# A change to a kernel

A Trainium2 kernel in raw Bass. Each change is traced through the code before it is run; then its result is given, and at the end why.

## The inputs

From the reference program:

~~~python
D_MODEL = 1024
BATCH = 1
SEQ = 256
DEPTH = 1
MEM_LEN = 256
EPS = 1e-6
S5_WIDTH = 512
S5_GROUP = 16
S5_GROUPS = S5_WIDTH // S5_GROUP
S5_STATE = 64
SGU_WIDTH = 1024
SGU_HEADS = 8
SGU_HEAD_DIM = SGU_WIDTH // SGU_HEADS
CHUNK = 128
XATTN_HEADS = 4
XATTN_HEAD_DIM = D_MODEL // XATTN_HEADS
D_FF = ((8 * D_MODEL // 3 + 255) // 256) * 256
OFF_U = S5_WIDTH
OFF_V = OFF_U + SGU_WIDTH
OFF_GA = OFF_V + SGU_WIDTH
OFF_GB = OFF_GA + D_MODEL
IN_COLS = OFF_GB + D_MODEL
DEPTH_2 = 2
GRID_W = 64
CTX_LEN = 256
HEAD_DIM = 64
BRANCH_WIDTH = D_MODEL // 2
FOURIER_GROUP_DIM = 64
FOURIER_GROUPS = BRANCH_WIDTH // FOURIER_GROUP_DIM
CONV_WIDTH = BRANCH_WIDTH
CONV_KERNEL = 31
GQA_Q_HEADS = BRANCH_WIDTH // HEAD_DIM
GQA_GROUP = 4
GQA_KV_HEADS = GQA_Q_HEADS // GQA_GROUP
DIFF_QK_DIM = HEAD_DIM
DIFF_V_DIM = 2 * HEAD_DIM
DIFF_HEADS = BRANCH_WIDTH // DIFF_V_DIM
N_BRANCH = 4
FFN_HIDDEN = -(-8 * D_MODEL // (3 * 256)) * 256
ROPE_BASE = 10000.0
Q_BLOCK = 128
LN_EPS = 1e-5
def setup_inputs(seed=0):
    out = dict(first_inputs(seed))
    for name, value in second_inputs(seed + 1).items():
        if name != "x":
            out[name + "_2"] = value
    return out
def setup_inputs(seed=0):
    import zlib
    import numpy as np
    out = dict(_drawn_inputs(seed))
    spreads = {}
    factors = {'mix_norm_g': 4.762,
     's5_lam_re': 8.0,
     's5_lam_im': 3.506,
     's5_log_step': 3.547,
     's5_b_re': 4.925,
     's5_b_im': 4.935,
     's5_c_re': 4.946,
     's5_c_im': 4.872,
     'sgu_ln_g': 8.0,
     'sgu_ln_b': 8.0,
     'sgu_bias': 7.574,
     'xattn_norm_g': 8.0,
     'mem_norm_g': 8.0,
     'ffn_norm_g': 3.892,
     'norm_mix_2': 8.0,
     'conv_b_2': 8.0,
     'conv_ln_g_2': 8.0,
     'conv_ln_b_2': 8.0,
     'q_norm_2': 8.0,
     'k_norm_2': 8.0,
     'lam_q1_2': 4.222,
     'lam_k1_2': 3.076,
     'lam_q2_2': 3.802,
     'lam_k2_2': 5.47,
     'diff_norm_2': 8.0,
     'norm_ffn_2': 6.851,
     'final_norm_2': 2.904}
    for name, (base, spread) in spreads.items():
        noise = np.random.default_rng([zlib.crc32(name.encode()), seed]).standard_normal(out[name].shape)
        drawn = base * np.exp(spread * noise) if base else spread * noise
        out[name] = __import__('jax').numpy.asarray(drawn.astype(out[name].dtype))
    for name, factor in factors.items():
        out[name] = (out[name] * factor).astype(out[name].dtype)
    return out
~~~

## The kernel

This version passes the check below. Parts that the changes do not touch are left out, as marked.

~~~python
from contextlib import ExitStack
import concourse.bass as bass
from concourse import mybir
import numpy as np
F32 = mybir.dt.float32
F32R = mybir.dt.float32r
ALU = mybir.AluOpType
ACT = mybir.ActivationFunctionType
AX = mybir.AxisListType
P = 128
T = 256
D = 1024
DC = D // P
HALF = 512
HC = HALF // P
F = 2816
FC = F // P
# ... lines 18 to 24 left out
HEAD = 64
# ... lines 26 to 36 left out
    at = 0
# ... lines 38 to 58 left out
BANKS = {"proj0": ((0, 1), (2, 3)), "gate1": ((0,), (1,), (2,), (0,)), "proj1": ((1, 2), (0, 1)),
# ... lines 60 to 66 left out
    at, uses = 0, [0] * 4
# ... lines 68 to 95 left out
DENSE_AT = {x: i for i, x in enumerate([x for x in EARLY if x[0] != "ada"])}
# ... lines 97 to 114 left out
def build(nc, t, out, consts):
    ctx = ExitStack()
    with ctx:
        def sb(name, shape, dt=F32):
            return ctx.enter_context(nc.sbuf_tensor(name, shape, dt))
        def sem(name):
            return ctx.enter_context(nc.semaphore(name))
# ... lines 122 to 137 left out
        behind_n = sb("behind_n", [P, 208])
        over = ExitStack()
        with over:
            hx = over.enter_context(nc.sbuf_tensor("hx", [P, DC, T], F32))
            hc = over.enter_context(nc.sbuf_tensor("hc", [P, DC, T], F32))
# ... lines 143 to 146 left out
        with over:
            kv = over.enter_context(nc.sbuf_tensor("kv", [P, 5632], F32))
# ... lines 149 to 151 left out
        rope = sb("rope", [P, 2, T])
# ... lines 153 to 157 left out
        swap = sb("swap", [P, P])
        dup = sb("dup", [P, 2, P])
# ... lines 160 to 171 left out
        soft = sb("soft", [P, 4, 4])
        q_scale = behind_n[:, 0:16].rearrange("p (a h) -> p a h", a=2)
# ... lines 174 to 179 stand in the diff
            hid_rest = over.enter_context(nc.sbuf_tensor("hid_rest", [P, FC, T], F32R))
        over = ExitStack()
        with over:
            b_high = over.enter_context(nc.sbuf_tensor("b_high", [P, HC, T], F32R))
            again = ExitStack()
            with again:
                b_sq = again.enter_context(nc.sbuf_tensor("b_sq", [P, HC, T], F32))
            b_rest = over.enter_context(nc.sbuf_tensor("b_rest", [P, HC, T], F32R))
            again = ExitStack()
            with again:
                work = again.enter_context(nc.sbuf_tensor("work", [P, 9216], F32))
# ... lines 191 to 199 left out
        acc = work[:, 2176:3200].rearrange("p (c t) -> p c t", c=HC)
        qk = work[:, 3200:4480].rearrange("p (c t) -> p c t", c=HC + 1)
        dq = work[:, 4480:5504].rearrange("p (c t) -> p c t", c=HC)
        t1 = work[:, 5504:6784].rearrange("p (c t) -> p c t", c=HC + 1)
        t2 = work[:, 6784:8064].rearrange("p (c t) -> p c t", c=HC + 1)
        oT = work[:, 8064:9088].rearrange("p (c t) -> p c t", c=HC)
# ... lines 206 to 221 left out
        kdup = kv[:, 0:1024].rearrange("p (h t) -> p h t", h=2)
        vrow = kv[:, 1024:1536].rearrange("p (a n) -> p a n", a=4)
        kdT = kv[:, 1536:3584].rearrange("p (h t) -> p h t", h=HC)
# ... lines 225 to 231 left out
        def kind_of(key):
            return key if key == "mem" else key[2:]
# ... lines 234 to 262 left out
        L = ctx.enter_context(nc.psum_tensor("L", [P, 4, 512], F32))
        M = ctx.enter_context(nc.psum_tensor("M", [P, 4, 512], F32))
# ... lines 265 to 276 left out
        x_out, s5_cblk, s5_add, ln_centred = sem("x_out"), sem("s5_cblk"), sem("s5_add"), sem("ln_centred")
        mid_in = [sem(f"mid_in{i}") for i in range(2)]
        fill_in = [sem(f"fill_in{i}") for i in range(2)]
        mid_done, fill_done, late_rows_in = sem("mid_done"), sem("fill_done"), sem("late_rows_in")
        bank_free = [sem(f"bank_free{i}") for i in range(4)]
        consts_in, params_in = sem("consts_in"), sem("params_in")
        sgu_in, dft_in, lam_in = sem("sgu_in"), sem("dft_in"), sem("lam_in")
        flats_set, dve_step, act_step, pool_step = sem("flats_set"), sem("dve_step"), sem("act_step"), sem("pool_step")
        turned, turned_out = sem("turned"), sem("turned_out")
        sq_ready, sum_ready, ms_ready, root_ready, scaled, n_high_ready, n_ready = [
            sem(x) for x in ("sq_ready", "sum_ready", "ms_ready", "root_ready", "scaled", "n_high_ready", "n_ready")]
        ada_row, ada_rows_in, mod_ready = sem("ada_row"), sem("ada_rows_in"), sem("mod_ready")
        silu_ready = sem("silu_ready")
        s5_act_in, s5_act, s5_coef_rows, s5_coef, s5_blk, s5_tab = [
            sem(x) for x in ("s5_act_in", "s5_act", "s5_coef_rows", "s5_coef", "s5_blk", "s5_tab")]
        s5_bt, s5_bu, s5_rot, s5_scan, s5_w, s5_y, s5_yout, xa_ready = [
            sem(x) for x in ("s5_bt", "s5_bu", "s5_rot", "s5_scan", "s5_w", "s5_y", "s5_yout", "xa_ready")]
        gelu_y, branch_ready, glu_sig, merged = [
            sem(x) for x in ("gelu_y", "branch_ready", "glu_sig", "merged")]
        ln_sum, ln_sq, ln_root, ln_ready, sgu_mm, sgu_out, m_split = [
            sem(x) for x in ("ln_sum", "ln_sq", "ln_root", "ln_ready", "sgu_mm", "sgu_out", "m_split")]
        h_ready, q_ready, k_ready, v_ready, scores, neg_max, expd, probs, probs_T, probs_T_high, attended, o_ready = [
            sem(x) for x in ("h_ready", "q_ready", "k_ready", "v_ready", "scores", "neg_max", "expd", "probs",
                             "probs_T", "probs_T_high", "attended", "o_ready")]
        probs_T_rest, op_high, op_rest = sem("probs_T_rest"), sem("op_high"), sem("op_rest")
        up_act, hid_ready = sem("up_act"), sem("hid_ready")
# ... lines 303 to 311 stand in the diff
        lam_dot, lam_exp = sem("lam_dot"), sem("lam_exp")
        stored, spilled, restored = sem("stored"), sem("spilled"), sem("restored")
        block = ctx.enter_context(nc.Block())
        def col(name, c, n=1):
            return cols[:, COLS[name] + c:COLS[name] + c + n]
# ... lines 317 to 329 left out
        def split_high(act, u):
# ... lines 331 to 335 left out
            nc.scalar.activation(w_high[:, u.first % 4, :], raw[:, u.first % 4, :], ACT.Copy).then_inc(high_ready, 1)
# ... lines 337 to 348 left out
        PASSES = (("c0", 0, 1), ("x0", 0, 0), ("c1", 1, 1), ("x1", 1, 0))
        NORM_H = [1, 2, 3, 4, 5, 6, 8, 7, 10, 9, 11, 12, 13]
        NORM_OF = {"c0": 4, "x0": 7, "c1": 9, "x1": 10}
        FFN_NORM = {"": 3, "c0": 6, "x0": 8, "x1": 11}
# ... lines 353 to 355 left out
        NORMS_BEHIND = {"mem": (3, 4, 5), "c0gqa": (6, 7), "x0gqa": (8, 9, 10), "x1gqa": (11,)}
        NEXT_NORM = {"": 4, "c0": 7, "x0": 9}
# ... lines 358 to 363 stand in the diff
        NREADY = {k: DC * i for i, k in enumerate((2, 3, 4, 6, 7, 8, 9, 10, 11))}
        NHIGH, NHIGH_EVENTS = {}, {}
        count = 0
        for x in ("yb", "merged", 2, "o_mem", 3, 4, "c0", 6, 7, "x0", 8, 9, 10, "x1", 11):
# ... lines 368 to 376 left out
        def evacuated(eng, name):
            for b in range(4):
                eng.wait_ge(bank_free[b], after(name, b))
# ... lines 380 to 391 left out
        def ended_at(key, i):
            return [(name, k) for name, k, q in quarters_at(key, i) if q == 3]
        TASKS = {}
        def _tasks():
            g = group = head = 0
            for key, heads, maps in [("mem", MEM_HEADS, 1)] + [(p + k, h, n) for p in ("c0", "x0", "x1")
                                                              for k, h, n in (("diff", DIFF_HEADS, 2), ("gqa", 8, 1))]:
                tasks = []
                for h in range(heads):
                    for qt in range(2):
                        for mp in range(maps):
                            tasks.append(dict(g=g, group=group, head=head, h=h, qt=qt, map=mp,
                                              whole=mp == maps - 1, end=mp == maps - 1 and qt == 1))
# ... lines 405 to 432 left out
        def split_of(key, what, h):
            kind, like = kind_of(key), operand(key, what, h)
            n, w, (home, at) = h // SHARE[kind][what], WORDS[kind][what], STORE[kind][what]
            other = hx_r if key[0] == "c" else hc_r
# ... lines 437 to 479 left out
        def _(sp):
# ... lines 481 to 575 left out
            for p, l in (("c0", 0), ("x0", 0), ("c1", 1), ("x1", 1)):
# ... lines 577 to 589 left out
                other = (hx if p == "c0" else hc)[:, :, :].rearrange("p a t -> p (a t)")
# ... lines 591 to 603 left out
        def _(pool):
            n = [0]
            def link(ins):
                n[0] += 1
                ins.then_inc(pool_step, 1)
                pool.wait_ge(pool_step, n[0])
# ... lines 610 to 633 left out
            def make_table(b):
# ... lines 635 to 652 left out
                pool.sem_inc(s5_tab, 1)
# ... lines 654 to 661 left out
            pool.wait_ge(ada_row, 4)
            rows_to_columns(pool, 3, late_rows_in)
# ... lines 664 to 670 stand in the diff
                        high, rest = split_of(key, what, h)
                        pool.wait_ge(op_high, done)
                        nc.gpsimd.tensor_tensor(rest, src, high.bitcast(F32), ALU.subtract).then_inc(op_rest, 1)
# ... lines 674 to 679 left out
        def _(pe):
            mm = nc.tensor.matmul
# ... lines 682 to 736 left out
            def whole_units(name, k0, before={}):
                for k in range(k0, COUNT[name]):
                    if k in before:
                        before[k]()
                    for q in range(4):
                        quarter_unit(name, k, q)
            def cols_linear(name, before={}, chunk=None, start=0, xh=n_high, xr=n_rest):
                def one(u, j, k):
                    if isinstance(j, int) and j in before:
                        before[j]()
                    if chunk is not None and u.first == FIRST[name]:
                        first_unit(u, k, name, chunk, xh, xr)
                    else:
                        cols_unit(u, k, name, xh, xr)
                each_unit(pe, name, one, start)
# ... lines 752 to 897 left out
            def early_cols(x, acts, chunk=None):
                w, bank = early_begin(x)
# ... lines 900 to 910 left out
            def early_rows(x, acts):
                w, bank = early_begin(x)
# ... lines 913 to 975 left out
            def turn_blocks(q, i0):
                for k in range(4):
                    i, nblk = (4 * q + k) // 8, (4 * q + k) % 8
                    if i0 == "b":
                        src = bblk[:, i, 4 * nblk:4 * nblk + 4, :, :].rearrange("p n g c -> p (n g c)")
                    else:
                        src = cblk[:, i, nblk, :, :].rearrange("p g k -> p (g k)")
# ... lines 983 to 1078 left out
            def turn_modulation(l, bank):
# ... lines 1080 to 1082 left out
                nc.tensor.transpose(M[:, bank, 0:96], ada_rows[0:96, l, :], ident[0:96, 0:96]).then_inc(mod_turned, 1)
            cols_linear("mem_o", before={1: lambda: turn_modulation(0, 2), 2: lambda: pe.wait_ge(ada_row, ADA_GROUPS)}, chunk=split_chunk(2))
            pe.wait_ge(mod_ready, 1)
            rows_m = m[:, :, :].rearrange("p a t -> p (a t)").rearrange("p (a n) -> p a n", a=2)
            def feed_forward(pre):
# ... lines 1088 to 1094 left out
                before = {0: lambda: pe.wait_ge(hid_ready, all_hid - 1), FC // 2 - 1: lambda: pe.wait_ge(hid_ready, all_hid)}
# ... lines 1096 to 1099 left out
            for num, (p, l, s) in enumerate(PASSES):
                own = 0 if s == 0 else 2
                full = p != "c1"
                nf = FULL_OF.get(p)
                rx = ROPE_OF.get(p)
                first_chunk = normed_chunk(NORM_OF[p])
# ... lines 1106 to 1113 stand in the diff
                    ins.then_inc(four1, 1)
                def fourier_tokens():
                    pe.wait_ge(dft_in, 16 * (nf + 1))
                    pe.wait_ge(four1c, 4 * (nf + 1))
                    for c in range(HC):
                        for i, (a, k) in enumerate(((0, 0), (0, 1), (1, 0), (1, 1))):
                            ins = mm(M[:, c // 2, c % 2 * T:(c % 2 + 1) * T], y1[:, c, a, k * P:(k + 1) * P], dft256[:, k, a, :],
                                     start=i == 0, stop=i == 3)
                    ins.then_inc(four2, 1)
                def q_sums():
                    evacuated(pe, p + "q")
                    pe.wait_ge(four1c, 4 * (nf + 1))
                    for qt in range(2):
                        for c in range(HC):
                            ins = mm(M[:, 3, 8 * qt + 2 * c:8 * qt + 2 * c + 2], dq[:, c, qt * P:(qt + 1) * P], pair_ones[:, 0:P:HEAD],
                                     start=True, stop=True)
                    ins.then_inc(qn_sum, 1)
                def turn_v():
# ... lines 1132 to 1181 stand in the diff
                    fourier_heads()
# ... lines 1183 to 1190 stand in the diff
                else:
                    cols_linear(p + "kv", chunk=first_chunk)
                    cols_linear(p + "dk", before={1: lambda: (norm(10), turn_v())})
                    rows_linear(p + "dv", before={1: square_sums})
                    continue
                def conv_sums(k, src):
                    pe.wait_ge(conv_st, 2 * nf + k)
                    if k == 2:
                        head_read(1)
                    for c in range(HC):
                        ins = mm(M[:, 3, T:2 * T], ones[:, :], src[:, c, :], start=c == 0, stop=c == HC - 1)
                    ins.then_inc(conv_stc, 1)
                def head_read(k):
                    pe.wait_ge(o_ready, NHEADS[p + "diff"] - DIFF_HEADS + k)
                def head_sums(c):
                    pe.wait_ge(on_sq, 4 * nf + c + 2)
                    head_read(4 if c else 3)
# ... lines 1208 to 1233 stand in the diff
                whole_units(p + "gate2", 2)
                whole_units(p + "proj2", 0)
                cols_linear(p + "out", chunk=split_chunk(3 + nf))
# ... lines 1237 to 1246 left out
        def _(act):
            A = nc.scalar.activation
            def linear(name, one, beside={}, start=0):
                def step(u, j, k):
                    ahead_high(act, u, UNITS)
                    if one is not None:
                        act.wait_ge(unit_done, u.count(1))
                        ins = one(j, k, u)
                        if ins is not None:
                            ins.then_inc(bank_free[k % 4], 1)
                    if isinstance(j, int) and j in beside:
                        beside[j]()
                each_unit(act, name, step, start)
            def out_to(name, dst, func=ACT.Copy, scale=1.0, beside={}, start=0):
                linear(name, lambda j, k, u: A(dst[:, 2 * j:2 * j + 2, :].rearrange("p a t -> p (a t)"), L[:, k % 4, :], func,
                                               scale=scale), beside, start)
# ... lines 1263 to 1299 left out
            def gate_out(name, k):
# ... lines 1301 to 1303 left out
                bank = BANKS[name[2:]][k][0] if at else k
                A(gate[:, 2 * k:2 * k + 2, :].rearrange("p a t -> p (a t)"), L[:, bank, :], ACT.Tanh,
                  scale=0.5).then_inc(bank_free[bank], 1)
            def unit_ended(name, k, more=True):
                if name[2:6] == "gate":
                    gate_out(name, k)
                if more:
                    ahead_high(act, Unit(FIRST[name] + k + 1), UNITS)
            def attention(key, beside={}, ahead=None):
# ... lines 1313 to 1315 left out
                def split(at, only=None):
                    for what, h, x, _ in SPLITS[key, at]:
# ... lines 1318 to 1323 left out
                        src = operand(key, what, h)
                        A(split_of(key, what, h)[0], src, ACT.Copy).then_inc(op_high, 1)
# ... lines 1326 to 1335 left out
                def turned_high(x):
                    act.wait_ge(probs_T, x["group"] + 1)
                    if x["qt"] == 0 and x["head"]:
                        act.wait_ge(attended, x["head"])
                    A(th[:, 0:nk // P, x["qt"] * P:(x["qt"] + 1) * P],
                      turned_bank[x["group"] % 2][:, 0:nk].rearrange("p (c q) -> p c q", q=P), ACT.Copy).then_inc(probs_T_high, 1)
# ... lines 1342 to 1346 left out
                if kind_of(key) == "diff":
                    ahead_high(act, Unit(FIRST[fill_units(key)[0][0]]), UNITS)
                for i, x in enumerate(tasks):
# ... lines 1350 to 1364 stand in the diff
            act.dma_start(rows[:, 0, :], s5rows("s5_lam_re")).then_inc(rows_in, 16)
            act.dma_start(rows[:, 1, :], s5rows("s5_lam_im")).then_inc(rows_in, 16)
            def rows_of(ap):
                return ap.rearrange("l (r k) -> (l r) k", k=P) if len(ap.shape) == 2 else ap.rearrange("(r k) -> r k", k=P)
            at = 0
            for name in COLS:
                src = rows_of(t[name])
                act.dma_start(par[at:at + src.shape[0], 0:P], src).then_inc(params_in, 16)
# ... lines 1373 to 1408 left out
            def early(x):
# ... lines 1410 to 1417 left out
                bank = L[:, DENSE_AT[x] % 2, :]
# ... lines 1419 to 1422 left out
                if name == "mem_v":
                    dst, src = mem_v[:, :, k * T:(k + 1) * T], bank.rearrange("p (a n) -> p a n", a=2)
                else:
                    to = {"xa": xaT, "zu": zu, "mem_k": mem_kT}[name]
                    dst, src = to[:, 2 * k:2 * k + 2, :].rearrange("p a t -> p (a t)"), bank
# ... lines 1428 to 1464 left out
            A(sgu_wt.rearrange("p h t -> p (h t)"), M[:, 2:4, :].rearrange("p a n -> p (a n)"), ACT.Copy).then_inc(sgu_w_out, 1)
            act.wait_ge(s5_yout, 8)
            A(yT, yT, ACT.Gelu_apprx_tanh).then_inc(gelu_y, 1)
            act.wait_ge(gelu_y, 1)
            A(b_high[:, :, :], yT, ACT.Copy).then_inc(glu_sig, 1)
# ... lines 1470 to 1477 stand in the diff
                early(x)
            split_high(act, Unit(1))
# ... lines 1480 to 1482 left out
            A(n_high[:, :, :], n_x[:, :, :], ACT.Copy).then_inc(n_again_high, 1)
            def glu_out(j, k, u):
                for b in range(2):
                    A(ln_square[:, 512 * b:512 * (b + 1)], L[:, b, :], ACT.Sigmoid).then_inc(bank_free[b], 1)
            linear("glu", glu_out)
            act.wait_ge(glu_sig, 2)
            A(b_high[:, :, :], yT, ACT.Copy).then_inc(glu_sig, 1)
# ... lines 1490 to 1558 left out
            shift_of = {NORM_OF[p]: (lambda c, l=l, s=s: mod[:, l, s * 48 + c:s * 48 + c + 1]) for p, l, s in PASSES}
            feed_forward("", hx, lambda c: flat[:, 0:1])
            for num, (p, l, s) in enumerate(PASSES):
                h = hc if s else hx
# ... lines 1563 to 1572 stand in the diff
                def q_roots():
                    act.wait_ge(qn_sum, nf + 1)
                    A(q_scale[:, :, :].rearrange("p a h -> p (a h)"), M[:, 3, 0:16], ACT.Sqrt, scale=1.0 / HEAD, bias=flat[:, 2:3]).then_inc(qn_root, 1)
                if p == "c0":
                    act.wait_ge(late_rows_in, 16 * 8 * 3)
                    act.dma_start(rope[:, :, :], consts["rope"].rearrange("p (a t) -> p a t", a=2)).then_inc(consts_in, 16)
                if full:
                    act.dma_start(dft256, consts["dft256"].rearrange("p (s l k) -> p s l k", s=2, l=2)).then_inc(dft_in, 16)
                    conv_mid = conv_in[:, :, PAD:PAD + T]
                    act.wait_ge(conv_a, 2 * nf + 1)
# ... lines 1583 to 1589 stand in the diff
                    act.wait_ge(conv_a, 2 * nf + 2)
                    for c in range(HC):
                        A(y1[:, c, :, :].rearrange("p a k -> p (a k)"), M[:, c, :], ACT.Copy).then_inc(four1c, 1)
                def kv_out(j, k, u):
                    A(qk[:, HC, :], L[:, k, 0:T], ACT.Copy)
                    return A(oT[:, 0, :], L[:, k, T:2 * T], ACT.Copy)
                linear(p + "kv", kv_out, {0: q_roots if full else lambda: squares_of(10, hx)})
                def fourier_out():
                    act.wait_ge(four2, nf + 1)
                    for b in range(2):
                        A(b_high[:, 2 * b:2 * b + 2, :].rearrange("p a t -> p (a t)"), M[:, b, :], ACT.Copy).then_inc(z_ready, 1)
                def squares():
                    evacuated(act, p + "kv")
                    A(t2[:, HC, :], qk[:, HC, :], ACT.Square).then_inc(qk_sq, 1)
                def roots():
                    act.wait_ge(qk_ms, num + 1)
                    A(t2[:, HC, :], t2[:, HC, :], ACT.Sqrt).then_inc(qk_root, 1)
# ... lines 1607 to 1630 left out
                def conv_silu():
                    act.wait_ge(conv_n, 3 * nf + 3)
                    multiplied(act, p + "proj0")
                    for c in range(HC):
                        A(acc[:, c, :], acc[:, c, :], ACT.Silu, bias=col("conv_ln_b_2", 4 * l + c)).then_inc(conv_sig, 1)
                    act.wait_ge(conv_sig, 4 * (nf + 1))
                    A(b_high[:, :, :], acc, ACT.Copy).then_inc(z_ready, 1)
                def head_square(c):
                    act.wait_ge(o_ready, NHEADS[p + "diff"] - 3 + c)
                    act.wait_ge(branch_ready, 2 + 4 * nf + 2)
                    A(acc[:, c, :], oT[:, c, :], ACT.Square).then_inc(on_sq, 1)
                def head_roots():
                    act.wait_ge(on_ms, 2 * nf + 2)
                    A(dq, dq, ACT.Sqrt).then_inc(on_root, 1)
                def heads_high():
                    act.wait_ge(q_ready, nf + 1)
                    multiplied(act, p + "proj1")
                    A(b_high[:, :, :], oT, ACT.Copy).then_inc(z_ready, 1)
                act.wait_ge(merged, 8 + 16 * nf)
                out_to(p + "gate0", gate, ACT.Tanh, scale=0.5)
                linear(p + "proj0", None)
                act.wait_ge(v_ready, num + 1)
                if rx is not None:
                    act.wait_ge(d_rot, 4 * rx + 4)
# ... lines 1655 to 1663 stand in the diff
                A(b_high[:, :, :], og, ACT.Copy).then_inc(z_ready, 1)
                unit_ended(p + "gate2", 2)
                unit_ended(p + "gate2", 3)
                unit_ended(p + "proj2", 0)
                unit_ended(p + "proj2", 1, more=False)
# ... lines 1669 to 1679 left out
        def _(dve):
            V = nc.vector
            n = [0]
            def link(ins):
                n[0] += 1
                ins.then_inc(dve_step, 1)
                dve.wait_ge(dve_step, n[0])
            def linear(name, one=None, beside={}, start=0, until={}):
                def step(u, j, k):
                    ahead_rest(dve, u, UNITS)
                    if isinstance(j, int) and j in until:
                        until[j]()
                    if one is not None:
                        dve.wait_ge(unit_done, u.count(1))
                        one(j, k, u)
                    if isinstance(j, int) and j in beside:
                        beside[j]()
                each_unit(dve, name, step, start)
# ... lines 1698 to 1759 left out
            def unit_ended(name, k, more=True):
                if name[2:6] == "proj":
                    merge_unit(name, k)
                if more:
                    ahead_rest(dve, Unit(FIRST[name] + k + 1), UNITS)
# ... lines 1765 to 1787 left out
            def attention(key, out_of, negl=None, beside={}, ahead=None):
# ... lines 1789 to 1791 left out
                def negative_max(x):
                    dve.wait_ge(scores, x["g"] + 1)
                    top = V.tensor_reduce(soft[:, x["g"] % 4, 0:1], score_bank[x["g"] % 2][:, 0:nk], AX.X, ALU.max, negate=True)
                    if kind_of(key) == "gqa":
                        link(top)
                        V.tensor_tensor(soft[:, x["g"] % 4, 1:2], soft[:, x["g"] % 4, 0:1], q_scale[:, x["qt"], x["h"]:x["h"] + 1],
                                        ALU.mult).then_inc(neg_max, 1)
                    else:
                        top.then_inc(neg_max, 1)
# ... lines 1801 to 1813 left out
                def turned_rest(x):
                    dve.wait_ge(probs_T_high, x["group"] + 1)
                    at = slice(x["qt"] * P, (x["qt"] + 1) * P)
                    V.tensor_tensor(tr[:, 0:nk // P, at], turned_bank[x["group"] % 2][:, 0:nk].rearrange("p (c q) -> p c q", q=P),
                                    th[:, 0:nk // P, at].bitcast(F32), ALU.subtract).then_inc(probs_T_rest, 1)
# ... lines 1819 to 1821 left out
                if ahead is None:
                    negative_max(tasks[0])
                    negative_max(tasks[1])
                else:
                    ahead(lambda: (negative_max(tasks[0]), negative_max(tasks[1])))
                for i, x in enumerate(tasks):
# ... lines 1828 to 1850 stand in the diff
                ins.then_inc(dve_step, 1)
            dve.wait_ge(rows_in, 16 * 3)
# ... lines 1853 to 2067 left out
            def feed_forward(pre, h, gain, shift, out_gain):
# ... lines 2069 to 2112 left out
                else:
                    p_ = [x for x in PASSES if NORM_OF[x[0]] == next_][0]
                    g_, s_ = mix_gain(*p_[1:]), mix_shift(*p_[1:])
                    src = hc if p_[2] else hx
# ... lines 2117 to 2134 left out
            for num, (p, l, s) in enumerate(PASSES):
                h = hc if s else hx
                own, kk = (2, T) if s else (0, 0)
                full, nf, rx = p != "c1", FULL_OF.get(p), ROPE_OF.get(p)
# ... lines 2139 to 2146 left out
                def k_normed():
                    dve.wait_ge(qk_root, num + 1)
                    link(V.reciprocal(t2[:, HC, :], t2[:, HC, :]))
                    V.scalar_tensor_tensor(qk[:, HC, :], qk[:, HC, :], cols2[:, 4 + l:5 + l], t2[:, HC, :], ALU.mult, ALU.mult).then_inc(qk_n, 1)
                def q_scales():
                    dve.wait_ge(qn_root, nf + 1)
                    link(V.reciprocal(q_scale[:, :, :], q_scale[:, :, :]))
# ... lines 2154 to 2160 left out
                def taps(k0, n_):
                    with dve.Fori(k0, k0 + n_) as k:
                        for c in range(DVE_CHUNKS):
                            dve.wait_ge(conv_step, CONV_STEPS * nf + HC + DVE_CHUNKS * (k - 2) + c + 1)
                            V.scalar_tensor_tensor(acc[:, c, :], conv_in[:, c, bass.ds(k, T)], tapc[:, l, bass.ds(4 * k + c, 1)], acc[:, c, :],
                                                   ALU.mult, ALU.add).then_inc(conv_step, 1)
# ... lines 2167 to 2169 left out
                def fourier_split():
                    dve.wait_ge(z_ready, 5 * nf + 2)
# ... lines 2172 to 2194 stand in the diff
                    link(V.tensor_tensor(acc, acc, rstd[:, :].unsqueeze(1).to_broadcast((P, HC, T)), ALU.add))
                    dve.sem_inc(conv_n, 1)
# ... lines 2197 to 2221 left out
                V.tensor_tensor(mid, mid, t1[:, 0:HC, :], ALU.mult).then_inc(conv_a, 1)
                dve.wait_ge(conv_a, 2 * nf + 2)
                for c in range(HC):
                    V.tensor_scalar(acc[:, c, :], conv_in[:, c, 0:T], tapc[:, l, c:c + 1], col("conv_b_2", 4 * l + c),
                                    ALU.mult, ALU.add).then_inc(conv_step, 1)
# ... lines 2227 to 2241 stand in the diff
                    linear(p + "gate0", beside={0: lambda: taps(24, 2), 1: lambda: taps(26, 2), 2: lambda: taps(28, 2),
                                                3: lambda: taps(30, 1)})
                    linear(p + "proj0", four_merged)
                taps_done()
                def head_means(c):
                    dve.wait_ge(on_sum, 2 * nf + c // 2 + 1)
                    V.tensor_scalar(dq[:, c:c + 2, :].rearrange("p a t -> p (a t)"), M[:, 3, :], 1.0 / P, EPS,
                                    ALU.mult, ALU.add).then_inc(on_ms, 1)
# ... lines 2250 to 2259 left out
                attention(p + "diff", lambda h_, bank: V.tensor_copy(oT[:, h_, :], bank[:, 0:T]), lam[:, l, 5:6],
                          {1: conv_centre, 7: conv_mean_square, 9: conv_scale, 11: conv_split, 15: lambda: head_means(0)})
# ... lines 2262 to 2291 left out
def shape_constants():
# ... lines 2293 to 2306 left out
    rope = np.concatenate([np.cos(angles), np.sin(angles)], 1)
    a, b = np.arange(P) % HEAD, np.arange(P)
    swap = np.zeros((P, P))
    for c in range(P):
        swap[c + half if a[c] < half else c - half, c] = -1 if a[c] < half else 1
    dup = np.concatenate([(i == j % HEAD) * 1.0, (i == HEAD + j % HEAD) * 1.0], 1)
# ... lines 2313 to 2316 left out
def kernel(**inputs):
# ... lines 2318 to 2320 left out
    arrays, t, consts = {}, {}, {}
# ... lines 2322 to 2325 left out
    for name, a in shape_constants().items():
        arrays[f"const_{name}"] = a
        consts[name] = nc.dram_tensor(f"const_{name}", a.shape, mybir.dt.from_np(a.dtype), kind="ExternalInput").ap()
# ... lines 2329 to 2332 left out
~~~

## The check

Each version is built for the chip and then run in the instruction-level simulator with its race detector on. The run must end, and the outputs must be finite and agree with the reference within bounds. A version can fail by a data race, a semaphore race, a deadlock, NaN or inf, wrong values, a read of memory that it has not written, or a refusal by the build. The simulator fills memory that was never written with NaN and refuses most reads of bytes that still belong to an earlier tile. The race detector takes semaphore waits and drains, with what follows from them, as order. Queue order serves between TensorE's matmuls and transposes, except in the row-tile case below; on another engine it does not order a compute instruction's write after an earlier compute instruction's read, whatever the distance. It also counts as data races, when nothing orders them, two engines on one PSUM bank and 32-partition quadrant, reads included; two matmuls from different row tiles of one tiling mode into one bank and quadrant; and two Pool instructions in which different Q7 cores both read or both write the same 16 partitions, the cores being counted from each operand's start partition. A wait on an engine's compute instruction covers its earlier compute instructions. Most reads of SBUF or PSUM bytes last written under another tensor's name are refused, padding included.

## Change 1, to the kernel above

~~~diff
--- before.py
+++ after.py
@@ -174,6 +174,8 @@
         rstd = sb("rstd", [P, T])
         m = sb("m", [P, DC, T])
         gate = sb("gate", [P, DC, T])
+        rope_sign = behind_n[:, 16:17]
+        halves = [m[:, 0:HC, :], m[:, HC:DC, :]]
         over = ExitStack()
         with over:
             hid_high = over.enter_context(nc.sbuf_tensor("hid_high", [P, FC, T], F32R))
@@ -303,9 +305,9 @@
         z_ready, four1, four1c, four2 = sem("z_ready"), sem("four1"), sem("four1c"), sem("four2")
         conv_a, conv_sig, conv_step, conv_st, conv_stc, conv_root, conv_n = [
             sem(x) for x in ("conv_a", "conv_sig", "conv_step", "conv_st", "conv_stc", "conv_root", "conv_n")]
-        qk_sq, qk_sum, qk_ms, qk_root, qk_n, qk_rot, d_rot, kd_dup, kd_dupc = [
-            sem(x) for x in ("qk_sq", "qk_sum", "qk_ms", "qk_root", "qk_n", "qk_rot", "d_rot",
-                             "kd_dup", "kd_dupc")]
+        qk_sq, qk_sum, qk_ms, qk_root, qk_n, half_in, d_rot, kd_in = [
+            sem(x) for x in ("qk_sq", "qk_sum", "qk_ms", "qk_root", "qk_n", "half_in", "d_rot",
+                             "kd_in")]
         qn_sum, qn_root = sem("qn_sum"), sem("qn_root")
         sq_added = sem("sq_added")
         on_sq, on_sum, on_ms, on_root = sem("on_sq"), sem("on_sum"), sem("on_ms"), sem("on_root")
@@ -358,6 +360,7 @@
         FULL_OF = {"c0": 0, "x0": 1, "x1": 2}
         ROPE_OF = {"x0": 0, "x1": 1}
         HID_OF = {"": 0, "c0": 1, "x0": 2, "x1": 3}
+        NUM_OF = {p[0]: i for i, p in enumerate(PASSES)}
         DVE_CHUNKS = HC
         CONV_STEPS = HC + DVE_CHUNKS * (TAPS - 1)
         SCALED = [DC * k for k in range(13)]
@@ -664,7 +667,35 @@
             add_squares(2)
             pool.wait_ge(ada_row, 5)
             rows_to_columns(pool, 4, late_rows_in)
+            def other_halves(dst, x):
+                for b in range(4):
+                    pool.dma_start(dst[32 * b:32 * (b + 1)], x[32 * (b ^ 1):32 * (b ^ 1) + 32]).then_inc(half_in, 16)
+            def rotation_operands(p, rx):
+                evacuated(pool, p + "q")
+                other_halves(halves[0], qk[:, 0:HC, :])
+                evacuated(pool, p + "dq")
+                other_halves(halves[1], dq)
+                evacuated(pool, p + "dk")
+                pool.wait_ge(d_rot, 4 * rx + 1)
+                other_halves(halves[0], t1[:, 0:HC, :])
+                pool.wait_ge(qk_n, NUM_OF[p] + 1)
+                pool.wait_ge(d_rot, 4 * rx + 2)
+                other_halves(halves[1][:, 0:1, :], qk[:, HC:HC + 1, :])
+            def doubled_keys(p):
+                pool.wait_ge(qk_n, NUM_OF[p] + 1)
+                if p in ROPE_OF:
+                    pool.wait_ge(d_rot, 4 * ROPE_OF[p] + 4)
+                at = T * PASSES[NUM_OF[p]][2]
+                for h in range(2):
+                    for a in range(2):
+                        pool.dma_start(kdup[HEAD * a:HEAD * (a + 1), h, at:at + T], qk[HEAD * h:HEAD * (h + 1), HC, :]).then_inc(kd_in, 16)
             for key in TASKS:
+                if key[2:] == "diff":
+                    if key == "x1diff":
+                        doubled_keys("c1")
+                    if key[:2] in ROPE_OF:
+                        rotation_operands(key[:2], ROPE_OF[key[:2]])
+                    doubled_keys(key[:2])
                 for at in range(-1, len(TASKS[key])):
                     for what, h, _, done in SPLITS[key, at]:
                         src = operand(key, what, h)
@@ -1106,8 +1137,6 @@
                 def fourier_heads():
                     evacuated(pe, p + "four")
                     pe.wait_ge(root_ready, NORM_OF[p] + (2 if p == "c0" else 1))
-                    if nf:
-                        pe.wait_ge(kd_dupc, num)
                     for c in range(HC):
                         for a in range(2):
                             ins = mm(M[:, c, a * T:(a + 1) * T], oT[:, c, a * P:(a + 1) * P], dft64[:, :], start=True, stop=True)
@@ -1132,50 +1161,17 @@
                     evacuated(pe, p + "kv")
                     if full:
                         pe.wait_ge(qn_root, nf + 1)
-                    if rx is not None:
-                        pe.wait_ge(d_rot, 4 * rx + 1)
                     for a in range(2):
                         ins = nc.tensor.transpose(M[:, 3, a * P:(a + 1) * P], oT[:, 0, a * P:(a + 1) * P], ident[:, :])
                     ins.then_inc(k_ready, 1)
                 def square_sums():
-                    if rx is not None:
-                        pe.wait_ge(d_rot, 4 * rx + 1)
                     pe.wait_ge(qk_sq, num + 1)
                     mm(M[:, 2, 0:T], pair_ones[:, :], t2[:, HC, :], start=True, stop=True).then_inc(qk_sum, 1)
-                def swap_halves(src, n, bank):
-                    for c in range(n):
-                        ins = mm(M[:, bank + c // 2, c % 2 * T:(c % 2 + 1) * T], swap[:, :], src[:, c, :], start=True, stop=True)
-                    ins.then_inc(qk_rot, 1)
-                def double_k(num, h, dst):
-                    if PASSES[num][0] in ROPE_OF:
-                        pe.wait_ge(d_rot, 4 * ROPE_OF[PASSES[num][0]] + 4)
-                    pe.wait_ge(qk_n, num + 1)
-                    pe.wait_ge(consts_in, 16 * 5)
-                    mm(dst, dup[:, h, :], qk[:, HC, :], start=True, stop=True).then_inc(kd_dup, 1)
-                def swap_q():
-                    pe.wait_ge(qn_root, nf + 1)
-                    swap_halves(qk, HC, 2)
-                def swap_dq():
-                    evacuated(pe, p + "dq")
-                    pe.wait_ge(branch_ready, 2 + 4 * nf + 1)
-                    swap_halves(dq, HC, 0)
-                def swap_dk():
-                    evacuated(pe, p + "dk")
-                    pe.wait_ge(qk_ms, num + 1)
-                    pe.wait_ge(v_ready, num + 1)
-                    swap_halves(t1, HC, 2)
-                def swap_k():
-                    pe.wait_ge(qk_n, num + 1)
-                    pe.wait_ge(d_rot, 4 * rx + 2)
-                    swap_halves(qk[:, HC:HC + 1, :], 1, 0)
                 if full:
                     cols_linear(p + "conv_u", chunk=first_chunk)
                     if p == "c0":
                         turn_modulation(1, 1)
                         norm(5)
-                    if p == "x1":
-                        double_k(num - 1, 0, M[:, 2, 0:T])
-                        double_k(num - 1, 1, M[:, 2, T:2 * T])
                     cols_linear(p + "conv_g")
                     cols_linear(p + "four")
                     cols_linear(p + "q")
@@ -1183,8 +1179,6 @@
                     cols_linear(p + "kv")
                     q_sums()
                     fourier_tokens()
-                    if rx is not None:
-                        swap_q()
                     cols_linear(p + "dq")
                     cols_linear(p + "dk", before={0: lambda: (turn_v(), square_sums())})
                     rows_linear(p + "dv")
@@ -1208,26 +1202,17 @@
                     for i in range(2):
                         ins = mm(M[:, 3, i * T:(i + 1) * T], ones[:, :], acc[:, c + i, :], start=True, stop=True)
                     ins.then_inc(on_sum, 1)
-                def both_k():
-                    head_read(2)
-                    for h in range(2):
-                        double_k(num, h, M[:, 3, h * T:(h + 1) * T])
-                if rx is not None:
-                    cols_linear(p + "gate0", before={0: swap_dq, 1: swap_dk, 2: swap_k})
-                    whole_units(p + "proj0", 0)
-                    pe.wait_ge(d_rot, 4 * rx + 4)
-                else:
-                    cols_linear(p + "gate0")
-                    whole_units(p + "proj0", 0)
+                cols_linear(p + "gate0")
+                whole_units(p + "proj0", 0)
                 pe.wait_ge(qk_n, num + 1)
                 pe.wait_ge(v_ready, num + 1)
                 def head_parts(a, qt):
                     return [((slice(a, a + HEAD), slice(qt * P, (qt + 1) * P)), (slice(a, a + HEAD), slice(None)))]
                 attention(p + "diff", p + "proj0", lambda h, mp, qt: head_parts(HEAD * mp, qt),
                           lambda h, bank: [(bank[:, 0:T], slice(0, P))],
-                          {0: lambda: conv_sums(1, acc), 6: lambda: conv_sums(2, b_sq), 10: both_k, 14: lambda: head_sums(0)},
+                          {0: lambda: conv_sums(1, acc), 6: lambda: conv_sums(2, b_sq), 14: lambda: head_sums(0)},
                           {0: lambda: pe.wait_ge(conv_n, 3 * nf + 1), 1: lambda: pe.wait_ge(conv_n, 3 * nf + 2),
-                           2: lambda: pe.wait_ge(kd_dupc, num + 1), 3: lambda: pe.wait_ge(on_ms, 2 * nf + 1)})
+                           3: lambda: pe.wait_ge(on_ms, 2 * nf + 1)})
                 attention(p + "gqa", p + "proj0", lambda h, mp, qt: head_parts(HEAD * (h % 2), qt),
                           lambda h, bank: [(bank[0:HEAD, 0:T], slice(0, HEAD))], {1: lambda: head_sums(2)},
                           {0: lambda: pe.wait_ge(on_ms, 2 * nf + 2)})
@@ -1350,15 +1335,24 @@
                     split(i)
                     if i + 1 < len(tasks):
                         exponentials(i + 1, tasks[i + 1])
-                    if i and tasks[i - 1]["whole"]:
-                        turned_high(tasks[i - 1])
-                    for name, k in ended_at(key, i - 1):
-                        unit_ended(name, k)
+                    if kind_of(key) == "diff":
+                        if x["whole"]:
+                            turned_high(x)
+                        for at in () if i % 2 else (i - 2, i - 1):
+                            for name, k in ended_at(key, at) if at >= -1 else ():
+                                unit_ended(name, k)
+                    else:
+                        if i and tasks[i - 1]["whole"]:
+                            turned_high(tasks[i - 1])
+                        for name, k in ended_at(key, i - 1):
+                            unit_ended(name, k)
                     if i in beside:
                         beside[i]()
-                turned_high(tasks[-1])
-                for name, k in ended_at(key, len(tasks) - 1):
-                    unit_ended(name, k)
+                if kind_of(key) != "diff":
+                    turned_high(tasks[-1])
+                for at in (len(tasks) - 2, len(tasks) - 1) if kind_of(key) == "diff" else (len(tasks) - 1,):
+                    for name, k in ended_at(key, at):
+                        unit_ended(name, k)
             def s5rows(name):
                 return t[name].rearrange("o d (n g) p -> (o d n) (g p)", g=2)
             act.dma_start(rows[:, 2, 0:2], t["s5_log_step"].rearrange("o d (n g) -> (o d n) g", g=2)).then_inc(rows_in, 16)
@@ -1470,8 +1464,6 @@
             split_high(act, Unit(0))
             act.wait_ge(ln_sum, 2)
             A(stats[:, :, 4], stats[:, :, 3], ACT.Sqrt).then_inc(ln_root, 1)
-            act.wait_ge(s5_tab, 7)
-            act.dma_start(dup[:, :, :], consts["dup"].rearrange("p (a k) -> p a k", a=2)).then_inc(consts_in, 16)
             act.wait_ge(early_done, EARLY_AT["ada", 31] + 1)
             ada_out(3, L[:, 2, :])
             for x in EARLY_END:
@@ -1563,10 +1555,6 @@
                 own = 2 if s else 0
                 full, nf, rx = p != "c1", FULL_OF.get(p), ROPE_OF.get(p)
                 kk = T if s else 0
-                def doubled_out(num, bank):
-                    at = T * PASSES[num][2]
-                    act.wait_ge(kd_dup, 2 * num + 2)
-                    A(kdup[:, :, at:at + T], M[:, bank, :].rearrange("p (h t) -> p h t", h=2), ACT.Copy).then_inc(kd_dupc, 1)
                 def q_out(j, k, u):
                     A(dq[:, 2 * j:2 * j + 2, :], L[:, k % 4, :].rearrange("p (a t) -> p a t", a=2), ACT.Square)
                     return A(qk[:, 2 * j:2 * j + 2, :], L[:, k % 4, :].rearrange("p (a t) -> p a t", a=2), ACT.Copy, scale=lam[:, l, 7:8])
@@ -1583,7 +1571,7 @@
                     beside = {0: lambda: squares_of(5, hx), 1: lambda: root_of(5)} if p == "c0" else {}
                     linear(p + "conv_u", lambda j, k, u: A(conv_mid[:, 2 * j:2 * j + 2, :],
                                                            L[:, k % 4, :].rearrange("p (a t) -> p a t", a=2), ACT.Copy), beside)
-                    out_to(p + "conv_g", t1, ACT.Sigmoid, beside={0: lambda: doubled_out(num - 1, 2)} if p == "x1" else {})
+                    out_to(p + "conv_g", t1, ACT.Sigmoid)
                     out_to(p + "four", oT)
                     linear(p + "q", q_out)
                     act.wait_ge(four1, nf + 1)
@@ -1655,9 +1643,8 @@
                 if p != "x1":
                     act.wait_ge(spilled, 16 * (nf + 1))
                 attention(p + "diff", {2: conv_squares, 8: conv_sqrt, 10: conv_silu,
-                                       11: lambda: doubled_out(num, 3),
                                        13: lambda: (head_square(0), head_square(1)), 15: lambda: head_square(2)})
-                act.wait_ge(kd_dupc, num + 1)
+                act.wait_ge(kd_in, 64 * (num + 1))
                 attention(p + "gqa", {0: lambda: head_square(3), 3: head_roots, 6: heads_high})
                 act.wait_ge(o_ready, NHEADS[p + "gqa"])
                 multiplied(act, p + "proj3")
@@ -1828,23 +1815,28 @@
                     normalise(i, x)
                     if (key, i - 2) in END_OF:
                         head_out(tasks[i - 2])
-                    if i and tasks[i - 1]["whole"]:
+                    if i and tasks[i - 1]["whole"] and kind_of(key) != "diff":
                         turned_rest(tasks[i - 1])
                     if kind_of(key) == "diff":
-                        for y in tasks[i + 1:i + 3] if i % 2 else ():
-                            negative_max(y)
+                        if x["whole"]:
+                            for y in tasks[i + 1:i + 3]:
+                                negative_max(y)
+                            turned_rest(x)
                     elif i + 2 < len(tasks):
                         negative_max(tasks[i + 2])
                     if i == 0 and kind_of(key) == "diff":
                         ahead_rest(dve, Unit(FIRST[fill_units(key)[0][0]]), UNITS)
-                    for name, k in ended_at(key, i - 1):
-                        unit_ended(name, k)
+                    for at in (i - 1,) if kind_of(key) != "diff" else () if i % 2 else (i - 2, i - 1):
+                        for name, k in ended_at(key, at) if at >= -1 else ():
+                            unit_ended(name, k)
                     if i in beside:
                         beside[i]()
-                turned_rest(tasks[-1])
+                if kind_of(key) != "diff":
+                    turned_rest(tasks[-1])
                 head_out(tasks[-1])
-                for name, k in ended_at(key, len(tasks) - 1):
-                    unit_ended(name, k)
+                for at in (len(tasks) - 2, len(tasks) - 1) if kind_of(key) == "diff" else (len(tasks) - 1,):
+                    for name, k in ended_at(key, at):
+                        unit_ended(name, k)
             R = lambda i: rows[:, i, :]
             def step(ins):
                 n[0] += 1
@@ -2172,23 +2164,24 @@
                     b_split(M[:, 0:2, :].rearrange("p b (c t) -> p (b c) t", c=2))
                 def bc(i, w):
                     return rope[:, i, :].unsqueeze(1).to_broadcast((P, w, T))
+                def signed_sines():
+                    dve.wait_ge(consts_in, 16 * 4)
+                    link(V.tensor_reduce(rope_sign, swap[:, :], AX.X, ALU.add, negate=True))
+                    link(V.tensor_scalar(rope[:, 1, :], rope[:, 1, :], rope_sign, None, ALU.mult))
+                def rotate(i, x, other, dst):
+                    dve.wait_ge(half_in, 64 * (4 * rx + i + 1))
+                    w = x.shape[1]
+                    link(V.tensor_tensor(other, other, bc(1, w), ALU.mult))
+                    link(V.tensor_tensor(x, x, bc(0, w), ALU.mult))
+                    V.tensor_tensor(dst, x, other, ALU.add).then_inc(d_rot, 1)
                 def rotate_q():
-                    dve.wait_ge(consts_in, 16 * 5)
-                    dve.wait_ge(qk_rot, 4 * rx + 1)
-                    link(V.tensor_tensor(t2[:, 0:HC, :], M[:, 2:4, :].rearrange("p b (c t) -> p (b c) t", c=2), bc(1, HC), ALU.mult))
-                    link(V.tensor_tensor(qk[:, 0:HC, :], qk[:, 0:HC, :], bc(0, HC), ALU.mult))
-                    V.tensor_tensor(qk[:, 0:HC, :], qk[:, 0:HC, :], t2[:, 0:HC, :], ALU.add).then_inc(d_rot, 1)
+                    rotate(0, qk[:, 0:HC, :], halves[0], qk[:, 0:HC, :])
+                def rotate_dq():
+                    rotate(1, dq, halves[1], dq)
+                def rotate_dk():
+                    rotate(2, t1[:, 0:HC, :], halves[0], kdT[:, :, 0:T])
                 def rotate_k():
-                    dve.wait_ge(qk_rot, 4 * rx + 4)
-                    link(V.tensor_tensor(t2[:, HC, :], M[:, 0, 0:T], rope[:, 1, :], ALU.mult))
-                    link(V.tensor_tensor(qk[:, HC, :], qk[:, HC, :], rope[:, 0, :], ALU.mult))
-                    V.tensor_tensor(qk[:, HC, :], qk[:, HC, :], t2[:, HC, :], ALU.add).then_inc(d_rot, 1)
-                def rotate_d(i, src, dst):
-                    dve.wait_ge(qk_rot, 4 * rx + 2 + i)
-                    rot = M[:, 2 * i:2 * i + 2, :].rearrange("p b (c t) -> p (b c) t", c=2)
-                    link(V.tensor_tensor(oT, rot, bc(1, HC), ALU.mult))
-                    link(V.tensor_tensor(src, src, bc(0, HC), ALU.mult))
-                    V.tensor_tensor(dst, src, oT, ALU.add).then_inc(d_rot, 1)
+                    rotate(3, qk[:, HC:HC + 1, :], halves[1][:, 0:1, :], qk[:, HC:HC + 1, :])
                 def conv_centre():
                     dve.wait_ge(conv_stc, 2 * nf + 1)
                     link(V.tensor_scalar(rstd[:, :], M[:, 3, T:2 * T], -1.0 / HALF, None, ALU.mult))
@@ -2227,15 +2220,15 @@
                 linear(p + "four", beside={0: lambda: taps(1, 2), 1: lambda: taps(3, 2)})
                 linear(p + "q", beside={0: lambda: taps(5, 2), 1: lambda: taps(7, 2)})
                 linear(p + "kv", beside={0: lambda: taps(9, 3)})
-                linear(p + "dq", beside={0: lambda: (taps(12, 4), q_scales(), rotate_q() if rx is not None else None), 1: lambda: taps(16, 2)})
+                linear(p + "dq", beside={0: lambda: (taps(12, 4), q_scales(), rotate_q() if rx is not None else signed_sines()), 1: lambda: taps(16, 2)})
                 linear(p + "dk", beside={0: lambda: (v_out(), mean_squares(), fourier_split(), taps(18, 1)), 1: lambda: taps(19, 2)})
                 linear(p + "dv", beside={0: lambda: (k_normed(), taps(21, 1)), 1: lambda: taps(22, 2)})
                 evacuated(dve, p + "dv")
                 def four_merged(j, k, u):
                     merge_unit(p + "proj0", k)
                 if rx is not None:
-                    linear(p + "gate0", beside={0: lambda: rotate_d(0, dq, dq), 1: lambda: taps(24, 2),
-                                                2: lambda: rotate_d(1, t1[:, 0:HC, :], kdT[:, :, 0:T]),
+                    linear(p + "gate0", beside={0: rotate_dq, 1: lambda: taps(24, 2),
+                                                2: rotate_dk,
                                                 3: lambda: (rotate_k(), taps(26, 1))})
                     linear(p + "proj0", four_merged, {1: lambda: taps(29, 2)}, until={0: lambda: taps(27, 2)})
                 else:
~~~

### Trace

1. The diff in order.
 - Aliases: `rope_sign` on `behind_n[:, 16:17]`, `halves` on the two halves of `m`.
 - Semaphores: `qk_rot`, `kd_dup` and `kd_dupc` go; `half_in` and `kd_in` arrive.
 - `NUM_OF` is added.
 - Pool: `other_halves`, `rotation_operands` and `doubled_keys` issue DMAs over `qk`, `dq`, `t1`, `m` and `kdup`.
 - PE: the swap and doubling matmuls (M banks 0 to 3) and several waits go.
 - ACT: `doubled_out` and the `dup` load go; `kd_in` is waited before gqa.
 - ACT and DVE attention: `turned_high`, `turned_rest` and `unit_ended` move for diff keys.
 - DVE: `signed_sines` and one `rotate` replace the three PSUM-fed rotations.

2. Are the rotation's values right? `swap[c + half, c] = -1` for the lower half of a head and `swap[c - half, c] = 1` for the upper, with half 32. A row sum gives +1 in lower rows and -1 in upper rows, and `negate=True` turns that to -1 and +1. The old product gave -x[c+32] below and +x[c-32] above. `32 * (b ^ 1)` pairs partitions 0-31 with 32-63 and 64-95 with 96-127. The values agree. `rope_sign` is column 16, just past `q_scale` at 0:16, and is written by a linked reduce before its use. `signed_sines` runs only for c0, because c1 has no `dq` linear on PE.

3. Are the operands legal? All new DMAs are SBUF to SBUF, float32 to float32, with partitions in dim 0. `halves[0]` is [P, 4, 256] and matches `qk[:, 0:HC, :]`. `halves[1][:, 0:1, :]` matches `qk[:, HC:HC + 1, :]`. Only the DVE reads the halves, from SBUF, at start partition 0. Nothing is refused here.

4. `consts_in` loses one load, `dup`, and the DVE wait falls from 80 to 64. The counts agree.

5. Is `m` free? `halves[0]` is filled after `evacuated(pool, p + "q")`, long after the previous pass used `m`, and `rotate_k` in gate0 step 3 precedes the proj0 merge. Refilling `halves[0]` with `t1` waits for `d_rot` 4*rx+1, which `rotate_q` gives; refilling `halves[1]` waits for 4*rx+2. Those reuses close. The `merge_unit` body is left out.

6. Count `half_in` for x0, rx = 0. One `other_halves` issues four DMAs, each `.then_inc(half_in, 16)`, so 64 a group:
 - group 0 (qk) brings the total to 64;
 - group 1 (dq) to 128;
 - group 2 (t1) to 192;
 - group 3 (k) to 256.

 The DVE waits `64 * (4 * rx + i + 1)`: 64, 128, 192, 256. For x1, rx = 1: 320, 384, 448, 512. The totals agree, so there is no deadlock from counting.

7. Can the wait for 64 be met by increments of group 1? Between the groups Pool executes only `evacuated(pool, p + "dq")`, four `bank_free` waits that ACT's evacuation raises. No Pool wait on `half_in` exists. Group 1 is therefore issued without group 0 having landed. The DMA page of the Trainium skill says that completion is not FIFO, that a DMA's semaphore increment arrives in parts from up to 16 engines, and that two DMAs in flight on one semaphore can satisfy the earlier one's wait too soon.

8. Does something else hold group 1 until `rotate_q` has passed? `rotate_q` stands in `beside[0]` of the DVE's dq linear. In `step`, `ahead_rest(dve, u, UNITS)` runs before the beside call. Even if it prepares only the next unit, dq unit 1 has its rest part before `rotate_q` starts. PE's `swap_q` is gone, so PE goes straight into dq, and ACT's evacuation of dq does not wait for `d_rot` in the printed lines. The DVE can be busy in `taps(12, 4)` while ACT finishes dq and Pool issues group 1. At `wait_ge(half_in, 64)`, 48 from group 0 plus 16 from group 1 also satisfies it.

9. The same holds later. Group 2 waits for `d_rot` 1 and dk's evacuation, neither of which implies that group 1 landed, so the wait for 128 can be met by group 2. Group 3 waits for `d_rot` 2 and `qk_n`, neither of which shows group 2 landed, so 192 can be met by group 3. Only 256 is the total of all that is outstanding. After an early release, `link(V.tensor_tensor(other, other, ...))` touches bytes that a DMA still writes.

10. `kd_in`: 64 for each pass, and ACT waits `64 * (num + 1)`. For c0, 64 is waited before x0's group can exist. x0 waits 128. c1's group is issued under key x1diff, and x1's wait for 256 is the total. Those waits are unambiguous.

11. Does `doubled_keys("c1")` finish reading `qk[:, HC, :]` in time? ACT's x1 `kv_out` writes `A(qk[:, HC, :], L[:, k, 0:T], ACT.Copy)` after waiting only for `unit_done`. The removed `pe.wait_ge(kd_dupc, num)` had held x1's four-heads step behind the doubling. The only new wait on `kd_in` comes before x1gqa, later than kv. The DMA's read and ACT's write are thus unordered: a data race, but in the last pass, x1. For x0 against c0, the ACT wait for 64 closes the same question.

12. The attention reorder: at an odd diff task, or a whole one, ACT turns the current task, and the DVE's `turned_rest(x)` waits for `probs_T_high` group + 1, which ACT gives after PE's transpose. On the DVE `negative_max` of the next two tasks comes before `turned_rest`, so their exponentials are not held behind it. `unit_ended` for i = 0 takes at = -2 (skipped) and -1; for i = 2, 0 and 1; the tail takes the last two. Each unit is ended once, the same on both engines. PE's attention body is left out; no cycle shows in the printed lines.

13. Weighing: the c0 pass issues no rotation DMAs and looks sound. The first fault met is in x0: the `half_in` wait for 64, with group 1 free to be in flight beside group 0, an ambiguity that follows from the missing ordering. The `qk` data race in x1 comes two passes later. The unordered access behind the early release in x0 could be reported as a data race instead. The forecast is a semaphore race on `half_in`.

Verdict before the run: it fails with a semaphore race (chance of passing: 5 in 100).

### Result

The version failed with a semaphore race.

~~~text
SemaphoreRace: Pool (I-1148) increments semaphore 223:half_in from 64 to 80 and is not ordered after DVE (I-21627)'s wait for it >= 64, which can be met by Pool (I-1140) (incremented it to 16), Pool (I-1141) (incremented it to 32), Pool (I-1142) (incremented it to 48), Pool (I-1143) (incremented it to 64) and also by Pool (I-1141) (incremented it to 32), Pool (I-1142) (incremented it to 48), Pool (I-1143) (incremented it to 64) and this update: on hardware the wait may pass after either.
~~~

## Trying a fix

Step 7 found the reported fault: Pool's group 1 raises `half_in` from 64 to 80 while the DVE's wait for 64 may still be open. Two semaphores by group parity repair it, since `d_rot` orders alternate groups. Step 11's unordered `qk` overwrite is mended with a `kd_in` wait.

~~~diff
--- before.py
+++ after.py
@@ -306,7 +306,8 @@
         conv_a, conv_sig, conv_step, conv_st, conv_stc, conv_root, conv_n = [
             sem(x) for x in ("conv_a", "conv_sig", "conv_step", "conv_st", "conv_stc", "conv_root", "conv_n")]
-        qk_sq, qk_sum, qk_ms, qk_root, qk_n, half_in, d_rot, kd_in = [
-            sem(x) for x in ("qk_sq", "qk_sum", "qk_ms", "qk_root", "qk_n", "half_in", "d_rot",
+        qk_sq, qk_sum, qk_ms, qk_root, qk_n, d_rot, kd_in = [
+            sem(x) for x in ("qk_sq", "qk_sum", "qk_ms", "qk_root", "qk_n", "d_rot",
                              "kd_in")]
+        half_in = [sem(f"half_in{i}") for i in range(2)]
         qn_sum, qn_root = sem("qn_sum"), sem("qn_root")
         sq_added = sem("sq_added")
@@ -668,18 +669,18 @@
             pool.wait_ge(ada_row, 5)
             rows_to_columns(pool, 4, late_rows_in)
-            def other_halves(dst, x):
+            def other_halves(i, dst, x):
                 for b in range(4):
-                    pool.dma_start(dst[32 * b:32 * (b + 1)], x[32 * (b ^ 1):32 * (b ^ 1) + 32]).then_inc(half_in, 16)
+                    pool.dma_start(dst[32 * b:32 * (b + 1)], x[32 * (b ^ 1):32 * (b ^ 1) + 32]).then_inc(half_in[i % 2], 16)
             def rotation_operands(p, rx):
                 evacuated(pool, p + "q")
-                other_halves(halves[0], qk[:, 0:HC, :])
+                other_halves(0, halves[0], qk[:, 0:HC, :])
                 evacuated(pool, p + "dq")
-                other_halves(halves[1], dq)
+                other_halves(1, halves[1], dq)
                 evacuated(pool, p + "dk")
                 pool.wait_ge(d_rot, 4 * rx + 1)
-                other_halves(halves[0], t1[:, 0:HC, :])
+                other_halves(2, halves[0], t1[:, 0:HC, :])
                 pool.wait_ge(qk_n, NUM_OF[p] + 1)
                 pool.wait_ge(d_rot, 4 * rx + 2)
-                other_halves(halves[1][:, 0:1, :], qk[:, HC:HC + 1, :])
+                other_halves(3, halves[1][:, 0:1, :], qk[:, HC:HC + 1, :])
             def doubled_keys(p):
                 pool.wait_ge(qk_n, NUM_OF[p] + 1)
@@ -1580,4 +1581,6 @@
                         A(y1[:, c, :, :].rearrange("p a k -> p (a k)"), M[:, c, :], ACT.Copy).then_inc(four1c, 1)
                 def kv_out(j, k, u):
+                    if num:
+                        act.wait_ge(kd_in, 64 * num)
                     A(qk[:, HC, :], L[:, k, 0:T], ACT.Copy)
                     return A(oT[:, 0, :], L[:, k, T:2 * T], ACT.Copy)
@@ -2170,5 +2173,5 @@
                     link(V.tensor_scalar(rope[:, 1, :], rope[:, 1, :], rope_sign, None, ALU.mult))
                 def rotate(i, x, other, dst):
-                    dve.wait_ge(half_in, 64 * (4 * rx + i + 1))
+                    dve.wait_ge(half_in[i % 2], 64 * (2 * rx + i // 2 + 1))
                     w = x.shape[1]
                     link(V.tensor_tensor(other, other, bc(1, w), ALU.mult))
~~~

Each parity's waits are 64 and 128 in x0, 192 and 256 in x1. Groups 2 and 3 follow `d_rot` 4*rx+1 and 4*rx+2, and x1's groups follow x0's fourth rotation, so no later increment can meet an earlier wait. ACT's x1 wait for 192 counts c1's doubling before `qk` is overwritten; x1's own doubling needs a later `qk_n`. The semaphore count returns to the original's. The remaining risk is a fault in left-out lines of x0, c1 or x1 that the first message hid. Chance of passing: 77 in 100.

The patched version passed the check.

The run confirms that the patched version passes with `half_in` split by parity; it was not run on a chip. That is a cure: only alternate groups share a count, and `d_rot` separates them. Adjacent groups may still be in flight together, so no overlap of theirs is given up. The `kd_in` wait in `kv_out` closes step 11's overwrite by the code, but no run tested it alone. In x0 and c1 it asks for counts that ACT has already waited for.

## Why change 1 failed

The deciding rule is in the message and in the Trainium skill's DMA page: a wait that a later DMA's increments can fill does not show that the earlier one landed, and DMAs do not finish in issue order. A chip can be harmed too: one DMA engine can post its share of the `dq` group while another has still to write its share of the `qk` group, so the count can reach 64 before `halves[0]` is whole. Before the change the rotation's swaps were PE matmuls that raised `qk_rot` in PE's order, so a later swap's increment could not stand in for an earlier one.

The trace in hindsight. The forecast was right, and steps 7 and 8 decided it. Step 8 leans on `ahead_rest`, whose body is left out, but the message confirms that nothing orders the `dq` group's increment after the wait. Step 9's ambiguities at 128 and 192 are likely the same fault; the run stopped at the first. Step 11's second fault was not reported for the failing version. Steps 10 and 12, no fault in `kd_in` or the attention reorder, agree with the pass.

To carry over. When several DMA groups are counted on one semaphore, check for each wait below the total whether a later group can be issued both before that wait has passed and before the groups it counts have landed; if so, its increments can stand in for the missing ones. Order after either one is enough.
